# A change to a kernel

A Trainium2 kernel in raw Bass. Each change is traced through the code before it is run; then its result is given, and at the end why.

## The inputs

From the reference program:

~~~python
D_MODEL = 1024
BATCH = 1
SEQ = 256
DEPTH = 1
GDN_HEADS = 8
GDN_HEAD_DIM = 128
GDN_WIDTH = GDN_HEADS * GDN_HEAD_DIM
SSD_HEADS = 16
SSD_HEAD_DIM = 64
SSD_WIDTH = SSD_HEADS * SSD_HEAD_DIM
SSD_GROUPS = 2
SSD_STATE = 128
BC_WIDTH = SSD_GROUPS * SSD_STATE
MIX_WIDTH = GDN_WIDTH + SSD_WIDTH
CONV_K = 7
CHUNK = 64
N_EXPERTS = 16
EXPERT_FF = 512
EC_FACTOR = 2
EPS = 1e-6
DT_MIN = 1e-3
DT_MAX = 0.1
CONV_CH = 3 * GDN_WIDTH + SSD_WIDTH + 2 * BC_WIDTH
GATE_CH = GDN_WIDTH + SSD_WIDTH
SCALAR_CH = 4 * GDN_HEADS + 2 * SSD_HEADS
PROJ_OUT = CONV_CH + GATE_CH + SCALAR_CH
F32 = jnp.float32
DEPTH_2 = 2
BLOCK = 128
NEG = -1e30
MLA_HEADS = 8
MLA_Q_RANK = 256
MLA_KV_RANK = 128
MLA_NOPE = 64
MLA_ROPE = 32
MLA_V = 64
MLA_WIDTH = MLA_HEADS * MLA_V
ROPE_THETA = 10000.0
SWA_HEADS = 8
SWA_KV_HEADS = 2
SWA_GROUP = SWA_HEADS // SWA_KV_HEADS
SWA_HEAD_DIM = 64
SWA_WINDOW = 128
SWA_WIDTH = SWA_HEADS * SWA_HEAD_DIM
SWA_KV_WIDTH = SWA_KV_HEADS * SWA_HEAD_DIM
N_BRANCH = 3
def setup_inputs(seed=0):
    out = dict(first_inputs(seed))
    for name, value in second_inputs(seed + 1).items():
        if name != "x":
            out[name + "_2"] = value
    return out
def setup_inputs(seed=0):
    import zlib
    import numpy as np
    out = dict(_drawn_inputs(seed))
    spreads = {}
    factors = {'conv_b': 3.408,
     'gdn_norm_w': 4.728,
     'ssd_D': 5.606,
     'ssd_norm_w': 3.967,
     'norm2_w': 3.921,
     'b_ada_2': 2.773,
     'g_q_2': 8.0,
     'g_kv_2': 3.103,
     'sink_2': 28.578,
     'lam_k1_2': 8.0,
     'lam_k2_2': 19.842,
     'lam_q2_2': 2.817,
     'g_sub_2': 3.165}
    for name, (base, spread) in spreads.items():
        noise = np.random.default_rng([zlib.crc32(name.encode()), seed]).standard_normal(out[name].shape)
        drawn = base * np.exp(spread * noise) if base else spread * noise
        out[name] = __import__('jax').numpy.asarray(drawn.astype(out[name].dtype))
    for name, factor in factors.items():
        out[name] = (out[name] * factor).astype(out[name].dtype)
    return out
~~~

## The kernel

This version passes the check below. Parts that the changes do not touch are left out, as marked.

~~~python
import math
from contextlib import ExitStack
import concourse.bass as bass
from concourse import mybir
import numpy as np
P = 128
F32 = mybir.dt.float32
F32R = mybir.dt.float32r
ALU = mybir.AluOpType
ACT = mybir.ActivationFunctionType
AX_X = mybir.AxisListType.X
EPS = 1e-6
T = 256
TT = T // P
D = 1024
DK = D // P
# ... lines 17 to 25 left out
NSB = NSC + 2 * GH
SQ = 32
QN = P // SQ
MIX = GATE_CH
MT = MIX // P
NE, CAP, FF = 16, 32, 512
EG = P // CAP
L2 = 2
HM, NOPE, ROPE, VM = 8, 64, 32, 64
QK_M = NOPE + ROPE
HS, KVS, DS = 8, 2, 64
HD, DD = 4, 64
WINDOW = 128
BUCKETS, MAX_DIST = 32, 128
RELS = 2 * T - 1
NEG = -1e30
BRANCH = 512
RQ, RKV = 256, 128
BIAS_W = 3 * P
QT0, KT0, VT0, XT0, BT0, CT0 = 0, 8, 16, 24, 32, 34
PROJ = CONV_CH + GATE_CH + SCAL
BLK = 4096
RING = 5
COLW = 512
HI = 2048
V_N1, V_N2, V_SSD, V_GDN, V_CB = 0, 8, 16, 24, 25
V_CW = P
V_CW_TILE = 3
V_GPRE = 3 * P + CT
V_GQ = V_GPRE + L2 * DK
V_GKV = V_GQ + L2 * 2
V_BADA = V_CB + CT
MODS = 3 * DK
V_GSUB = V_BADA + L2 * MODS
V_C = V_GSUB + L2
class Steps:
    def __init__(self, sem, names):
        self.sem, self.names, self.n = sem, names.split(), 0
    def at(self, name, r=0):
        return r * len(self.names) + self.names.index(name) + 1
    def one(self, name):
        due = self.names[self.n % len(self.names)]
        assert due == name, (due, name)
        self.n += 1
        return 1
def t5_bucket(rel):
    nb = BUCKETS // 2
    exact = nb // 2
    n = np.abs(rel)
    nf = np.maximum(n, 1).astype(np.float32)
    large = exact + (np.log(nf / np.float32(exact)) / np.float32(math.log(MAX_DIST / exact))
                     * np.float32(nb - exact)).astype(np.int32)
    return np.where(rel > 0, nb, 0) + np.where(n < exact, n, np.minimum(large, nb - 1))
LEVELS = (5, 6)
def constants_mixer():
    i = np.arange(P)
    row, col = i[:, None], i[None, :]
    eye = np.eye(P)
    parts = [eye, np.ones((P, P)), col >= row, col <= row,
             np.where(col >= row, 0.0, NEG), np.where(col <= row, 0.0, NEG)]
    for b in LEVELS:
        m = np.where((row // (2 << b) == col // (2 << b)) & (row // (1 << b) % 2 == 1)
                     & (col // (1 << b) % 2 == 0), -1.0, eye)
        parts += [m, m.T]
    parts += [row // SQ == col // SQ]
    return np.stack(parts, 1).astype(np.float32)
def constants_experts():
    return np.broadcast_to(np.arange(1, CAP + 1, dtype=np.float32), (P, CAP)).copy()
def constants_attention():
    pos = np.arange(T, dtype=np.float32)
    inv = np.float32(10000.0) ** (-np.arange(0, ROPE, 2, dtype=np.float32) / np.float32(ROPE))
    ang = (pos[:, None] * inv[None, :]).astype(np.float32)
    cs = np.concatenate([np.cos(ang), np.sin(ang)], 1).astype(np.float32)
    cs = cs.reshape(TT, P, ROPE).transpose(1, 0, 2).reshape(P, TT * ROPE)
    ex = np.eye(P, dtype=np.float32)[::-1]
    rel = np.arange(RELS) - (T - 1)
    hot = np.zeros((P, 2 * T), np.float32)
    hot[t5_bucket(rel), np.arange(RELS)] = 1
    far = np.zeros((P, 2 * T), np.float32)
    far[:HS, :RELS] = np.where(np.abs(rel) <= WINDOW, 0, NEG)
# ... lines 106 to 115 stand in the diff
        plan += [("w_ada_2", l, 0, DK, n * COLW, COLW) for n in range(3 * D // COLW)]
# ... lines 117 to 124 stand in the diff
        for b in range(3):
            section = [("w_in_2", l, 0, DK, c0, n) for c0, n in SECTIONS[b]]
            plan += section if b == 0 else section[1:]
            gate = [("w_in_2", l, 0, DK, GATES0 + b * D + c * COLW, COLW) for c in range(2)]
            latent = [("w_uq_2", l, 0, RQ // P, 0, HM * QK_M), ("w_ukv_2", l, 0, RKV // P, 0, HM * (NOPE + VM))]
            plan += gate[0:1] + latent + gate[1:] if b == 0 else gate
            if b < 2:
                plan.append(("w_in_2", l, 0, DK, *SECTIONS[b + 1][0]))
            plan.append((("w_o_mla_2", "w_o_swa_2", "w_o_diff_2")[b], l, 0, BRANCH // P, 0, D))
        plan += [("w_out_2", l, 0, DK, half * COLW, COLW) for half in range(2)]
    return plan
SPLIT = ("w_in_2", "w_o_mla_2", "w_o_swa_2", "w_o_diff_2", "w_out_2")
SECTIONS = [[(0, 512), (512, 416)], [(928, 512), (1440, 256), (1696, 512)],
            [(2208, 512), (2720, 512), (3232, 512), (3744, 512)]]
GATES0 = 4256
def hybrid_kernel(nc, A, out, scratch):
    plan = stream_plan()
    parts_of = [(n, i, -(-k * w // HI)) for n, (name, _, _, k, _, w) in enumerate(plan) if name in SPLIT
                for i in range(-(-k * w // HI))]
    n1, n2 = (next(n for n, block in enumerate(plan) if block[0] == name) for name in ("w_gate", "w_in_2"))
    slot = [n % 2 if n < n1 else RING if n == n1 + 5 else (n - n1 + (2 if n < n1 + 5 else 1)) % RING if n < n2 else (n - n2) % (RING - 1) for n in range(len(plan))]
    slot = [{4: 0, 0: 4}.get(s, s) if n1 <= n < n2 else s for n, s in enumerate(slot)]
    ctx = ExitStack()
    with ctx:
        def sem(name):
            return ctx.enter_context(nc.semaphore(name))
        def sb(name, *dims, where=None):
            return (where or ctx).enter_context(nc.sbuf_tensor(name, [P, *dims], F32))
        def twin(name, *dims, where=None):
            with ExitStack() as first:
                a = sb(name, *dims, where=first)
            return a, (where or ctx).enter_context(nc.sbuf_tensor(name + "_r", [P, *dims], F32R))
        bank = [ctx.enter_context(nc.psum_tensor(f"bank{i}", [P, 512], F32)) for i in range(8)]
        ring, ring_r = zip(*[twin(f"ring{i}", BLK) for i in range(RING - 1)])
        with ExitStack() as first:
            ring += (sb(f"ring{RING - 1}", BLK, where=first),)
        with ExitStack() as first:
            hq_r = first.enter_context(nc.sbuf_tensor("hq_r", [P, 2, HI], F32R))
        wo_home = [hq_r[:, i // 2, i % 2 * HI // 2:(i % 2 + 1) * HI // 2].rearrange("p (k n) -> p k n", k=2) for i in range(4)]
        qkT = sb("qkT", 2 * HM, T)
        w_hi, w_hi_r = zip(*[twin(f"w_hi{i}", HI) for i in range(2)])
        xres = sb("xres", TT, D)
        xT, xT_r = twin("xT", DK, T)
        cols = sb("cols", 4 * P)
        eye = sb("eye", P)
        small = sb("small", 64)
        ccol = sb("ccol", DK)
        modc = sb("modc", L2 * MODS)
        g_sub = sb("g_sub", L2)
        one32 = sb("one32", 1)
        w_r = sb("w_r", DK, 2 * NE)
        slots = sb("slots", CAP)
        n2_rows = sb("n2_rows", DK)
        with ExitStack() as st:
            tri = sb("tri", 6 + 2 * len(LEVELS) + 1, P, where=st)
            nmask_r, eye_r = (st.enter_context(nc.sbuf_tensor(n, [P, k, P], F32R)) for n, k in (("nmask_r", 4), ("eye_r", 1)))
            brow = sb("brow", NSC, where=st)
            arow = sb("arow", NSC, where=st)
            drow = sb("drow", SH, where=st)
            xnat = sb("xnat", TT, SH * SP_, where=st)
            bnat = sb("bnat", TT, SG * P, where=st)
            sz = sb("sz", TT, NSB, where=st)
            sa = sb("sa", TT, NSB, where=st)
            sl = sb("sl", TT, NSB, where=st)
            dt = sb("dt", TT, NSB, where=st)
            g = sb("g", TT, NSC, where=st)
            gc = sb("gc", TT, NSC, where=st)
            neg_eg = sb("neg_eg", TT, NSC, where=st)
            eg = sb("eg", TT, NSC, where=st)
            ed = sb("ed", TT, NSC, where=st)
            beta = sb("beta", TT, 2 * GH, where=st)
            nbias = sb("nbias", TT, 2 * GH, where=st)
            lnd = sb("lnd", TT, 2 * SH, where=st)
            halves_r, gT_r, hot_r = (st.enter_context(nc.sbuf_tensor(n, [P, *dims], F32R)) for n, dims in (
                ("halves_r", (TT, 2 * NSC)), ("gT_r", (TT, P)), ("hot_r", (NSC,))))
            bed = sb("bed", TT, 2 * GH, where=st)
            dted = sb("dted", TT, NSC, where=st)
            ntmp = sb("ntmp", 2, 512, where=st)
            late_all = sb("late", 4, 512, where=st)
            cT, cT_r = twin("cT", CT, T, where=st)
# ... lines 205 to 251 left out
        with ExitStack() as st:
# ... lines 253 to 255 left out
            hid = sb("hid", 2, FF, where=st)
            hidT = sb("hidT", 2, FF, where=st)
            f_norm = sb("f_norm", D, where=st)
            aff = sb("aff", TT, NE, where=st)
# ... lines 260 to 264 left out
            posn = sb("posn", TT, NE, where=st)
            sel = w_hi_r[0][:, 0:TT * NE * CAP].rearrange("p (t n) -> p t n", t=TT)
            selw = w_hi[0][:, TT * NE * CAP:2 * TT * NE * CAP].rearrange("p (t n) -> p t n", t=TT)
# ... lines 268 to 270 left out
            xsT = sb("xsT", DK, NE * CAP, where=st)
            selwT = sb("selwT", NE // EG, T, where=st)
# ... lines 273 to 275 left out
            same = small[:, 32:32 + NE]
# ... lines 277 to 315 left out
        gmask = {b: tri[:, 6 + 2 * i:8 + 2 * i, :] for i, b in enumerate(LEVELS)}
# ... lines 317 to 331 left out
        def parts(block):
            name, i, k0, nk, c0, n = block
            if isinstance(i, tuple):
                return [A[name][0, e].rearrange("(p k) n -> p (k n)", p=P)[:, k0 * n:(k0 + nk) * n] for e in i]
            return [A[name][i].rearrange("(k p) n -> p k n", p=P)[:, k0:k0 + nk, c0:c0 + n]]
        def arrived(n):
            return 16 * sum(len(parts(plan[m])) for m in range(n + 1) if slot[m] == slot[n])
        def block_free(n):
            if plan[n][0] in SPLIT:
                return hi_read, max(h for h, part in enumerate(parts_of) if part[0] == n) + 1
            return used, sum(block[0] not in SPLIT for block in plan[:n + 1])
# ... lines 343 to 345 left out
        for h, (n, i, m) in enumerate(parts_of):
            name, l, _, _, c0, w = plan[n]
# ... lines 348 to 356 left out
        def part_views(h):
            n, i, m = parts_of[h]
            nk, w = plan[n][3], plan[n][5]
# ... lines 360 to 369 left out
        conv_pe = Steps(sem("conv_pe"), "pair")
# ... lines 371 to 378 left out
        norm_sq = Steps(sem("norm_sq"), "pair")
        norm_pe = Steps(sem("norm_pe"), "pair")
        norm_act = Steps(sem("norm_act"), "pair")
        norm_dve = Steps(sem("norm_dve"), "pair")
# ... lines 383 to 412 left out
        mix_gdn, mix_ssd = Steps(sem("mix_gdn"), "pair"), Steps(sem("mix_ssd"), "mixed")
# ... lines 414 to 421 left out
        n_out = next(n for n, block in enumerate(plan) if block[0] == "w_out")
# ... lines 423 to 437 left out
        gat_pe = Steps(sem("gat_pe"), "k")
        gat_act = Steps(sem("gat_act"), "k")
        sw_pe = Steps(sem("sw_pe"), "bank")
        sw_dve = Steps(sem("sw_dve"), "bank")
        cmb_bank = [bank[i] for i in (6, 3, 7, 0)]
        ex_pe = Steps(sem("ex_pe"), "gate up hT y0 y1")
# ... lines 444 to 510 left out
        def _(sp):
            sp.dma_start(xres[:], A["x"][0].rearrange("(t p) d -> p t d", p=P)).then_inc(load_x, 16)
            sp.dma_start(eye[:], A["tri"][:, 0, :]).then_inc(load_eye, 16)
            for i, (name, at, lo, n) in enumerate(ROW_LOADS):
# ... lines 515 to 523 left out
            for n, (name, _, _, nk, _, w) in enumerate(plan):
# ... lines 525 to 530 left out
                for i, src in enumerate(parts(plan[n])):
                    dst = ring[slot[n]][:, i * nk * w:(i + 1) * nk * w]
                    if not isinstance(plan[n][1], tuple):
# ... lines 534 to 537 left out
                if n == 1:
                    for i in range(2):
                        sp.dma_start(w_r[:, :, i * NE:(i + 1) * NE], A["w_router"][0].rearrange("(k p) e -> p k e", p=P)
# ... lines 541 to 551 left out
        def _(pe):
            taken = [0]
            def take(name):
                n = taken[0]
                taken[0] += 1
                got, _, _, nk, _, w = plan[n]
                assert got == name, (got, name)
                nk *= len(parts(plan[n]))
                pe.wait_ge(landed[slot[n]], arrived(n))
                return ring[slot[n]][:, 0:nk * w].rearrange("p (k n) -> p k n", k=nk)
            pending = []
            def block_read():
                pending.append((used, 1))
# ... lines 565 to 567 left out
            def take_split(name):
                n = taken[0]
                taken[0] += 1
                assert plan[n][0] == name and parts_of[part[0]][:2] == (n, 0), (plan[n], name)
# ... lines 572 to 582 left out
            def mm(o, lhsT, rhs, start=True, stop=True):
                return release(nc.tensor.matmul(o, lhsT, rhs, start=start, stop=stop))
# ... lines 585 to 592 left out
            for i, n in enumerate(ROWS_IN):
# ... lines 594 to 609 left out
            def conv_tiles(pair, w, j):
                b = pair % 4
                if pair >= 4:
                    pe.wait_ge(conv_in.sem, 2 * (pair - 4) + 2)
# ... lines 614 to 617 left out
                last.then_inc(conv_pe.sem, conv_pe.one("pair"))
# ... lines 619 to 628 left out
            for n in range(CONV_CH // COLW):
                w = take("w_in")
# ... lines 631 to 637 left out
                if n == 1:
                    pe.wait_ge(load_tri, 16)
                    pe.wait_ge(front_dve.sem, front_dve.at("g"))
                    for i, m in enumerate(("fw", "bw", "ones")):
# ... lines 642 to 649 left out
                block_read()
# ... lines 651 to 662 left out
            def gate_block(n):
                w = take("w_in")
                for t in range(TT):
                    gate_tile(n, t, w)
                block_read()
# ... lines 668 to 703 left out
            first_gate = take("w_in")
# ... lines 705 to 710 left out
            block_read()
# ... lines 712 to 725 left out
            def ada_rows(n, r):
                w = take("w_ada_2")
# ... lines 728 to 738 left out
                block_read()
# ... lines 740 to 758 left out
            for r in range(GH // 2):
# ... lines 760 to 801 left out
                for s in range(2):
# ... lines 803 to 806 left out
                    for i, (c, d) in enumerate(FIRST):
                        last = mm(q4(D_[s], i), Y[s][:, 2 * c + d, :], vnat[:, c, h * GD:(h + 1) * GD])
                    last.then_inc(p_.sem, p_.one("u"))
                for s in range(2):
# ... lines 811 to 813 left out
                    for i, (c, d) in enumerate(FIRST):
                        last = mm(q4(A_[s], i), knat[:, c, h * GD:(h + 1) * GD], LT[:, h, i, :])
                    last.then_inc(p_.sem, p_.one("S"))
                for s in range(2):
                    h = 2 * r + s
                    p_, d_, a_ = gdn_pe[s], gdn_dve[s], gdn_act[s]
                    pe.wait_ge(a_.sem, a_.at("S", r))
                    for i, (c, d) in enumerate(SECOND):
                        last = mm(q4(B_[s], i), cT[:, KT0 + h, c * P:(c + 1) * P], LT[:, h, 2 + i, :])
                    last.then_inc(p_.sem, p_.one("K2"))
                    for i, (c, d) in enumerate(SECOND):
                        last = mm(q4(D_[s], i), cT[:, QT0 + h, c * P:(c + 1) * P], LT[:, h, 2 + i, :])
                    last.then_inc(p_.sem, p_.one("Q2"))
                for s in range(2):
# ... lines 828 to 830 left out
                    for i, (c, d) in enumerate(SECOND):
# ... lines 832 to 835 left out
                for s in range(2):
# ... lines 837 to 840 left out
                    for c, (f, w_) in enumerate(((0, 3), (2, 1))):
# ... lines 842 to 914 left out
            for k8 in range(2):
                for half in range(2):
                    take("w_out")
# ... lines 918 to 936 left out
                                           (w_high[:, k, :], w_lo[:, k, :]), m == 0, m == MT - 1)
                            if k8 and j == 3:
                                last.then_inc(out_pe.sem, out_pe.one("q"))
                        if k8 == 0 or j < 3:
                            last.then_inc(wo_read, 1)
                    block_read()
            pe.wait_ge(load_router, 64)
            pe.wait_ge(rt_act.sem, rt_act.at("n1"))
            logit_sums(0)
            token_transposes(1)
            logit_sums(1).then_inc(rt_pe.sem, rt_pe.one("sums"))
            pe.wait_ge(rt_dve.sem, rt_dve.at("sums"))
            for t in range(TT):
                last = mm(bank[4][:, t * NE:(t + 1) * NE], work[:, t * P:(t + 1) * P], same)
            last.then_inc(rt_pe.sem, rt_pe.one("logits"))
            pe.wait_ge(rt_dve.sem, rt_dve.at("aff"))
            for t in range(TT):
                last = tr(bank[5][0:NE, t * P:(t + 1) * P], aff[:, t, :])
            last.then_inc(rt_pe.sem, rt_pe.one("affT"))
            pe.wait_ge(rt_dve.sem, rt_dve.at("mask"))
            for t in range(TT):
                last = tr(bank[4][:, t * NE:(t + 1) * NE], seqs[0:NE, t * P:(t + 1) * P])
            last.then_inc(rt_pe.sem, rt_pe.one("posn"))
            def gather(k0):
                for k in range(k0, k0 + 4):
                    if k >= 4:
                        pe.wait_ge(gat_act.sem, k - 3)
                    for t in range(TT):
                        mm(bank[4 + k % 4][:], xn2_hi[:, t, k::DK], sel[:, t, :], t == 0, False)
                    for t in range(TT):
                        if k == 0:
                            pe.wait_ge(rt_pool.sem, t + 1)
                        last = mm(bank[4 + k % 4][:], xn2_r[:, t, k::DK], sel[:, t, :], False, t == TT - 1)
                    last.then_inc(gat_pe.sem, 1)
            pe.wait_ge(rt_dve.sem, rt_dve.at("sel"))
            pe.wait_ge(rt_act.sem, rt_act.at("hi1"))
            gather(0)
            def select_weights():
                pe.wait_ge(rt_dve.sem, rt_dve.at("selw"))
                for i in range(2):
                    for j in range(4):
                        gi, t = 2 * i + j // 2, j % 2
                        last = tr(q4(bank[6 + i], j), selw[:, t, gi * P:(gi + 1) * P])
                    last.then_inc(sw_pe.sem, 1)
            def bias_strip(h):
                if h == 0:
                    pe.wait_ge(table_in, 16)
                    pe.wait_ge(load_flip, 16)
                if h == 1:
                    pe.wait_ge(sw_dve.sem, 1)
                if h >= 2:
                    pe.wait_ge(pre_act.sem, pre_act.at(f"b{h - 2}"))
                nc.tensor.matmul(bank[3 + 3 * (h % 2)][:, 0:BIAS_W], flip, strips[:, h, :], start=True, stop=True
                                 ).then_inc(pre_pe.sem, pre_pe.one(f"b{h}"))
            def modulation_gates():
                pe.wait_ge(pre_dve.sem, pre_dve.at("mod"))
                pe.wait_ge(sw_dve.sem, 2)
                for i in range(4):
                    l, half = i // 2, i % 2
                    if i == 1:
                        pe.wait_ge(pre_act.sem, pre_act.at("b10"))
                    if i >= 2:
                        pe.wait_ge(pre_dve.sem, pre_dve.at(f"g{i - 2}"))
                    for j in range(4):
                        c = l * MODS + 2 * DK + 4 * half + j
                        last = mm(q4(bank[7 if i % 2 == 0 else 3], j), modc[:, c:c + 1].to_broadcast([P, P]), eye[:])
                    last.then_inc(pre_pe.sem, pre_pe.one(f"g{i}"))
            combined = [(i, g) for g in range(NE // EG - 1) for i in range(3)] + [(3, g) for g in range(NE // EG - 1)]
            def combine(i, g):
                t, half = i // 2, i % 2
                return mm(cmb_bank[i][:], selwT[:, g, t * P:(t + 1) * P], ysb[g][:, half * 512:(half + 1) * 512],
                          g == 0, g == NE // EG - 1)
            def combine_next():
                if combined[0] == (0, 0):
                    pe.wait_ge(pre_act.sem, pre_act.at("b11"))
                    pe.wait_ge(pre_dve.sem, pre_dve.at("g3"))
                if combined[0] == (0, NE // EG - 2):
                    pe.wait_ge(ex_dve.sem, ex_dve.at("y0", NE // EG - 2))
                    pe.wait_ge(ex_act.sem, ex_act.at("y1", NE // EG - 2))
                combine(*combined.pop(0))
# ... lines 1017 to 1045 stand in the diff
                for j in range(4):
                    last = tr(q4(bank[2], j), hid[:, gi % 2, j::FF // P])
                last.then_inc(ex_pe.sem, ex_pe.one("hT"))
                pe.wait_ge(ex_act.sem, ex_act.at("hT", gi))
                if gi:
                    pe.wait_ge(ex_dve.sem, ex_dve.at("y0", gi - 1))
                    pe.wait_ge(ex_act.sem, ex_act.at("y1", gi - 1))
                for pair in range(2):
                    for k0 in range(0, FF // P, 2):
                        w = take("w_down")
                        for half in range(2):
                            for k in range(2):
                                for i in range(2):
                                    j = 2 * pair + i
                                    at = (k0 + k) * P + j * CAP
                                    last = mm(bank[4 + half][j * CAP:(j + 1) * CAP, :], hidT[:, gi % 2, at:at + CAP],
                                              w[:, 2 * i + k, half * 512:(half + 1) * 512], k0 + k == 0, k0 + k == FF // P - 1)
                            if pair and k0:
                                last.then_inc(ex_pe.sem, ex_pe.one(f"y{half}"))
                        block_read()
                        if gi == 1:
                            bias_strip(8 + 2 * pair + k0 // 2)
                        if gi == NE // EG - 1:
                            combine_next()
            pe.wait_ge(ex_dve.sem, ex_dve.at("y0", 3))
            pe.wait_ge(ex_act.sem, ex_act.at("y1", 3))
            for i in range(4):
                combine(i, NE // EG - 1).then_inc(cmb_pe.sem, 1)
            xs, os_ = [xT_hi[:], xT_r[:]], [oT_hi[:], oT_r[:]]
            def at(pair, *index):
                return [v[index] for v in pair]
            every = slice(None)
            def job_bank(ahead=0):
                n = pj_pe.n + ahead
                _, j = branch_of(n)
                if j >= 4:
                    pe.wait_ge(pj_act.sem, n - 3)
                return bank_of(n)
            def channel_job(w, n, o):
                for i in range(n // P):
                    for k in range(DK):
                        last = mm3(o[:, i * T:(i + 1) * T], at(w, every, k, slice(i * P, (i + 1) * P)), at(xs, every, k),
                                   k == 0, k == DK - 1)
                last.then_inc(pj_pe.sem, pj_pe.one("job"))
            def gate_sums(w, t, c, o):
                for k in range(DK):
                    last = mm3(o[:, c * T:(c + 1) * T], at(xs, every, k, slice(t * P, (t + 1) * P)), at(w, every, k),
                               k == 0, k == DK - 1)
                if c:
                    last.then_inc(gt_pe.sem, gt_pe.one("group"))
            early = {}
            def gate_early(c, t):
                if (c, t) == (0, 0):
                    take_split("w_in_2")
                if t == 0:
                    early[c] = next_part()
                gate_sums(early[c], t, c, bank[2 + t])
                if t:
                    part_read()
            def normed_transposes(l, t):
                pe.wait_ge(ln_dve.sem, ln_dve.at(f"xn{t}", l))
                for i in range(2):
                    for j in range(4):
                        k = 4 * i + j
                        last = tr(q4(bank[2 * t + i], j), xn3[:, t, k * P:(k + 1) * P])
                    last.then_inc(ln_pe.sem, ln_pe.one(f"x{2 * t + i}"))
            def first_jobs(l, t, sections):
                pe.wait_ge(xs_dve.sem, xs_dve.at(f"x{2 * t}", l))
                if l:
                    pe.wait_ge(w2_dve.sem, w2_dve.at(f"x{t}", l - 1))
                for ws, (kind, lo, n, _, _) in zip(sections, proj_jobs(0)[t]):
                    o = job_bank()
                    if t == 0:
                        m = take_split("w_in_2")
                    else:
                        m = len(ws)
                    for c in range(m):
                        if t == 0:
                            ws.append(next_part())
                        for k in range(DK):
# ... lines 1126 to 1134 left out
            for l in range(L2):
# ... lines 1136 to 1140 left out
                for b in range(3):
# ... lines 1142 to 1177 left out
                    if b == 0:
# ... lines 1179 to 1187 left out
                        w = take("w_uq_2")
# ... lines 1189 to 1195 left out
                        block_read()
                        w = take("w_ukv_2")
# ... lines 1198 to 1203 left out
                        block_read()
# ... lines 1205 to 1214 left out
                            last.then_inc(tq_pe.sem, tq_pe.one("bank"))
# ... lines 1216 to 1288 left out
                        last.then_inc(ot_pe.sem, ot_pe.one("bank"))
# ... lines 1290 to 1306 left out
                        last.then_inc(ot_pe.sem, ot_pe.one("bank"))
# ... lines 1308 to 1333 left out
                        last.then_inc(yt_pe.sem, yt_pe.one("bank"))
# ... lines 1335 to 1353 left out
        def _(act):
# ... lines 1355 to 1385 left out
            def conv_silu(n):
                if n in conv_mine(True):
                    act.wait_ge(conv_pool.sem, conv_mine(True).index(n) + 1)
                else:
                    act.wait_ge(conv_dve.sem, conv_mine(False).index(n) + 1)
# ... lines 1391 to 1408 left out
            for n in range(CT):
# ... lines 1410 to 1419 left out
                if n in conv_mine(True):
                    if conv_mine(True).index(n):
                        act.wait_ge(conv_pool.sem, conv_mine(True).index(n))
# ... lines 1423 to 1482 left out
            for r in range(GH // 2):
# ... lines 1484 to 1507 left out
                    act.wait_ge(p_.sem, p_.at("S", r))
                    f(LT[:, h, 2:4, :], bank[3 * s][:, 0:2 * P].rearrange("p (i n) -> p i n", i=2), ACT.Copy
                      ).then_inc(a_.sem, a_.one("S"))
                for s, h, p_, d_, a_, o_ in each():
                    act.wait_ge(p_.sem, p_.at("Q2", r))
                    for i, (c, d) in enumerate(((1, 0), (0, 1))):
# ... lines 1514 to 1607 left out
            for k in range(DK):
                act.wait_ge(gat_pe.sem, k + 1)
                f(xsT[:, k, :], bank[4 + k % 4][:], ACT.Copy, scale=n2_rows[:, k:k + 1]).then_inc(gat_act.sem, 1)
# ... lines 1611 to 1615 left out
            for gi in range(NE // EG):
# ... lines 1617 to 1619 left out
                act.wait_ge(ex_pe.sem, ex_pe.at("gate", gi))
                if gi >= 2:
                    act.wait_ge(ex_pe.sem, ex_pe.at("hT", gi - 2))
# ... lines 1623 to 1626 left out
                act.wait_ge(ex_pe.sem, ex_pe.at("hT", gi))
# ... lines 1628 to 1631 left out
                act.wait_ge(ex_pe.sem, ex_pe.at("y1", gi))
# ... lines 1633 to 1660 left out
            def latent_squares(t):
                act.wait_ge(pj_act.sem, pj_act.n)
                for i, (lo, n) in enumerate(((0, RQ), (RQ, RKV))):
# ... lines 1664 to 1713 left out
                              ACT.Copy).then_inc(tq_act.sem, tq_act.one("bank"))
# ... lines 1715 to 1738 left out
                          scale=g_sub[:, l:l + 1] if b == 2 else 1.0).then_inc(ot_act.sem, ot_act.one("bank"))
# ... lines 1740 to 1792 left out
                      ).then_inc(yt_act.sem, yt_act.one("bank"))
# ... lines 1794 to 1809 left out
        def _(dve):
# ... lines 1811 to 1830 left out
            for i, n in enumerate(ROWS_IN):
# ... lines 1832 to 1952 left out
            for r in range(GH // 2):
# ... lines 1954 to 1982 left out
                for s, h, p_, d_, a_, o_ in each():
                    dve.wait_ge(p_.sem, p_.at("K2", r))
                    for i, (c, d) in enumerate(((1, 0), (0, 1))):
# ... lines 1986 to 2008 left out
            def delta_gates(i):
# ... lines 2010 to 2015 left out
                last.then_inc(mix_gdn.sem, mix_gdn.one("pair"))
# ... lines 2017 to 2028 left out
                last.then_inc(mixT_dve.sem, mixT_dve.one("bank"))
# ... lines 2030 to 2092 left out
            nc.vector.tensor_reduce(same, eye[:].rearrange("p (j e) -> p e j", j=4)[:, 0:NE, :], AX_X, ALU.add
# ... lines 2094 to 2108 left out
            lg = bank[4][:, 0:TT * NE].rearrange("p (t e) -> p t e", t=TT)
            te = [P, TT, NE]
# ... lines 2111 to 2116 left out
            link(nc.vector.tensor_copy(affT[0:NE, :], bank[5][0:NE, 0:T]))
            src = affT
            for i in range(CAP // 8):
                dst = work if i % 2 == 0 else affT
                link(nc.vector.max(best[0:NE, :], src[0:NE, :]))
                link(nc.vector.match_replace(dst[0:NE, :], best[0:NE, :], src[0:NE, :], -1.0))
                src = dst
            link(ts(work[0:NE, :], src[0:NE, :], 0.0, None, ALU.is_lt))
            link(nc.vector.tensor_tensor_scan(seqs[0:NE, :], ones_t[0:NE, :], work[0:NE, :], 0.0, ALU.mult, ALU.add))
            tt(seqs[0:NE, :], seqs[0:NE, :], work[0:NE, :], ALU.mult).then_inc(rt_dve.sem, rt_dve.one("mask"))
# ... lines 2127 to 2131 left out
            tec = [P, NE, CAP]
            sv = [sel[:, t, :].rearrange("p (e c) -> p e c", e=NE) for t in range(TT)]
# ... lines 2134 to 2137 left out
            for t in range(TT):
                last = tt(selw[:, t, :].rearrange("p (e c) -> p e c", e=NE), sv[t].bitcast(F32),
# ... lines 2140 to 2158 left out
            for gi in range(NE // EG):
                dve.wait_ge(ex_pe.sem, ex_pe.at("up", gi))
# ... lines 2161 to 2169 left out
                dve.wait_ge(ex_pe.sem, ex_pe.at("y0", gi))
# ... lines 2171 to 2221 left out
            for l in range(L2):
                for b in range(3):
                    n_b = 3 * l + b
                    if b == 0:
# ... lines 2226 to 2229 left out
                        for t in range(TT):
                            for i, (lo, n) in enumerate(((0, RQ), (RQ, RKV))):
# ... lines 2232 to 2332 left out
                        ins.then_inc(os_dve.sem, os_dve.one("bank"))
# ... lines 2334 to 2398 left out
        def _(pool):
# ... lines 2400 to 2404 left out
            for i, n in enumerate(conv_mine(True)):
# ... lines 2406 to 2484 left out
            for i, n in enumerate(("q1", "q2", "k1", "k2")):
# ... lines 2486 to 2498 left out
            for q in range(2 * len(parts_of)):
                n = parts_of[q // 2][0]
                raw_, _, hi = piece(q)
                if q % 2 == 0:
# ... lines 2503 to 2508 left out
                    if plan[n][0] == "w_out_2" and home == "q0" or home == "p":
                        pool.wait_ge(un_V.sem, 8 * (3 * plan[n][1] + (3 if home == "q0" else 0)))
                    if home == "g":
                        pool.wait_ge(bo_dve.sem, 12 * plan[n][1])
                nc.gpsimd.tensor_copy(hi, raw_).then_inc(hi_done.sem, hi_done.one("piece"))
_INS = ["x", "norm1_w", "w_in", "conv_w", "conv_b", "gdn_A_log", "gdn_dt_bias", "gdn_norm_w", "ssd_A_log",
        "ssd_dt_bias", "ssd_D", "ssd_norm_w", "w_out", "norm2_w", "w_router", "w_gate", "w_up", "w_down",
# ... lines 2516 to 2541 left out
~~~

## The check

Each version is built for the chip and then run in the instruction-level simulator with its race detector on. The run must end, and the outputs must be finite and agree with the reference within bounds. A version can fail by a data race, a semaphore race, a deadlock, NaN or inf, wrong values, a read of memory that it has not written, or a refusal by the build. The simulator fills memory that was never written with NaN and refuses most reads of bytes that still belong to an earlier tile. The race detector takes semaphore waits and drains, with what follows from them, as order. Queue order serves between TensorE's matmuls and transposes, except in the row-tile case below; on another engine it does not order a compute instruction's write after an earlier compute instruction's read, whatever the distance. It also counts as data races, when nothing orders them, two engines on one PSUM bank and 32-partition quadrant, reads included; two matmuls from different row tiles of one tiling mode into one bank and quadrant; and two Pool instructions in which different Q7 cores both read or both write the same 16 partitions, the cores being counted from each operand's start partition. A wait on an engine's compute instruction covers its earlier compute instructions. Most reads of SBUF or PSUM bytes last written under another tensor's name are refused, padding included.

## Change 1, to the kernel above

~~~diff
--- before.py
+++ after.py
@@ -106,10 +106,10 @@
     return np.concatenate([cs, ex, hot, far], 1).astype(np.float32)
 LAM_INIT = [0.8 - 0.6 * math.exp(-0.3 * l) for l in range(L2)]
 SCALE_M = float(QK_M) ** -0.5
-def pair_order(e):
-    if e == 0:
-        return [(w, k) for k in (0, DK // 2) for w in ("w_gate", "w_up")]
-    return [(w, k) for w in ("w_gate", "w_up") for k in (0, DK // 2)]
+def group_order(g):
+    if g == 0:
+        return [(pair, w, k) for k in (0, DK // 2) for pair in range(2) for w in ("w_gate", "w_up")]
+    return [(pair, w, k) for pair in range(2) for w in ("w_gate", "w_up") for k in (0, DK // 2)]
 def stream_plan():
     plan = [("w_in", 0, 0, DK, n * COLW, COLW) for n in range((CONV_CH + GATE_CH) // COLW)]
     for l in range(L2):
@@ -117,8 +117,7 @@
     for k in range(0, MT, DK):
         plan += [("w_out", 0, k, DK, half * COLW, COLW) for half in range(2)]
     for g in range(NE // EG):
-        for e in range(g * EG, (g + 1) * EG, 2):
-            plan += [(w, (e, e + 1), k, DK // 2, 0, FF) for w, k in pair_order(e)]
+        plan += [(w, (g * EG + 2 * pair, g * EG + 2 * pair + 1), k, DK // 2, 0, FF) for pair, w, k in group_order(g)]
         for e in range(g * EG, (g + 1) * EG, 2):
             plan += [("w_down", (e, e + 1), k, FF // P // 2, 0, D) for k in (0, FF // P // 2)]
     for l in range(L2):
@@ -1017,29 +1016,28 @@
             for gi in range(NE // EG):
                 if gi:
                     pe.wait_ge(ex_dve.sem, ex_dve.at("h", gi - 1))
-                for pair in range(2):
-                    for i_block, (name, k0) in enumerate(pair_order(gi * EG + 2 * pair)):
-                        o = ("w_gate", "w_up").index(name)
-                        w = take(name)
-                        if gi == pair == 0 and i_block in (0, 2):
-                            pe.wait_ge(gat_act.sem, k0 + DK // 2)
-                        for k in range(DK // 2):
-                            for i in range(2):
-                                j = 2 * pair + i
-                                e = gi * EG + j
-                                last = mm(bank[o][j * CAP:(j + 1) * CAP, :], xsT[:, k0 + k, e * CAP:(e + 1) * CAP],
-                                          w[:, i * (DK // 2) + k, :], k0 + k == 0, k0 + k == DK - 1)
-                        block_read()
-                        if gi == pair == 0 and i_block == 1:
-                            gather(4)
-                        if gi == 1:
-                            bias_strip(4 * pair + i_block)
-                        if gi == NE // EG - 1:
-                            combine_next()
-                        if pair and k0:
-                            last.then_inc(ex_pe.sem, ex_pe.one(("gate", "up")[o]))
-                    if gi == 0 and pair == 0:
+                for i_block, (pair, name, k0) in enumerate(group_order(gi)):
+                    o = ("w_gate", "w_up").index(name)
+                    w = take(name)
+                    if gi == 0 and i_block in (0, 4):
+                        pe.wait_ge(gat_act.sem, k0 + DK // 2)
+                    for k in range(DK // 2):
+                        for i in range(2):
+                            j = 2 * pair + i
+                            e = gi * EG + j
+                            last = mm(bank[o][j * CAP:(j + 1) * CAP, :], xsT[:, k0 + k, e * CAP:(e + 1) * CAP],
+                                      w[:, i * (DK // 2) + k, :], k0 + k == 0, k0 + k == DK - 1)
+                    block_read()
+                    if gi == 0 and i_block == 3:
+                        gather(4)
+                    if gi == 0 and i_block == 5:
                         select_weights()
+                    if gi == 1:
+                        bias_strip(i_block)
+                    if gi == NE // EG - 1:
+                        combine_next()
+                    if pair and k0:
+                        last.then_inc(ex_pe.sem, ex_pe.one(("gate", "up")[o]))
                 if gi == 2:
                     modulation_gates()
                 pe.wait_ge(ex_dve.sem, ex_dve.at("h", gi))
~~~

### Trace

1. The diff, in order.
 - `pair_order(e)` becomes `group_order(g)`, which returns eight (pair, name, k) triples for each group.
 - `stream_plan` builds the gate and up blocks from it. This touches block order, and through it the `ring` slots, `landed` and `used`.
 - The two nested PE loops become one loop over eight blocks. It touches banks 0 and 1, `xsT`, the `gat_act` waits, `gather(4)` (banks 4 to 7), `select_weights()` (banks 6 and 7), `bias_strip`, `combine_next`, and the `gate` and `up` increments of `ex_pe`.

2. The order for g=0, by hand: (0,gate,0), (0,up,0), (1,gate,0), (1,up,0), (0,gate,4), (0,up,4), (1,gate,4), (1,up,4). For g of 1 to 3: (0,gate,0), (0,gate,4), (0,up,0), (0,up,4), then the same for pair 1. The old plan had the latter order for every pair except the first. Group 0 alone changes, and each group still has eight blocks.

3. Does the plan name the right experts? The tuple is `(g * EG + 2 * pair, g * EG + 2 * pair + 1)`. With EG=4, g=0, pair=1 gives (2,3), and g=3, pair=1 gives (14,15). PE uses `e = gi * EG + j` with `j = 2 * pair + i`, giving 2,3 and 14,15. The weight index `i * (DK // 2) + k` runs 0..7, matching two parts of nk=4 placed by `i * nk * w`. PE and the plan both call `group_order(gi)`, so names, pairs and k0 agree.

4. Ring slots. From n1 the slots are 2,3,4,0,1, swapped to 2,3,0,4,1, then slot 5 for n1+5, then 2 for n1+6. They depend on position only. Every block is 2*4*512 = 4096 elements, equal to BLK, so each exchanged block fits the same slot. `arrived(n)` counts two parts for every gate or up block, as before. `block_free` counts non-split blocks, and that count is unchanged.

5. Can a load wait on a PE action that has moved behind its own block? `gather(4)` moved from after block 1 to after block 3, so blocks n1+2 and n1+3 must not need it. Their slots 0 and 4 hold earlier weights: slot 0 is used by n%2 blocks before n1. The allocation order also suggests that slot 4 shares bytes with `hq_r`, the home of the `w_out` pieces. Both uses end before the expert loop. `select_weights` moved from after block 3 to after block 5, so n1+4 (slot 1) and n1+5 (slot 5) must not need it. Slot 1 was likewise a `w_out` slot. The buffer and special waits of slot 5 stand in left-out lines and cannot be checked; this remains a small risk.

6. `gat_act` by hand. `gather(0)` precedes the loop, and ACT raises the count to 4 as it fills `xsT` for k=0..3. Block 0 waits for `k0 + DK // 2` = 4. Blocks 1, 2 and 3 have k0=0 and read `xsT[:, 0..3, ...]`, which that wait covers. `gather(4)` then waits for 1,2,3,4, which are already met, and raises `gat_pe` to 8. ACT copies k=4..7, reaching 8. Block 4 waits for 4+4 = 8 before reading k=4..7, and blocks 5 to 7 come after it on the same queue. No read of `xsT` precedes its write, and no cycle forms.

7. Is the column range of pair 1 written that early? ACT writes `xsT[:, k, :]`, all 512 columns. Columns 64:128, for experts 2 and 3, exist with each k.

8. Accumulation in PSUM. Bank 0 now has pair 0's sums open while pair 1 starts at block 2. Outputs are partitions `j * CAP:(j + 1) * CAP`, so 0-31, 32-63, 64-95 and 96-127: one quadrant for each j. The Trainium skill's "PSUM — Partial Sum Buffer" states that a first matmul clears bits in the bank on the quadrants it writes, and that groups in different quadrants of one bank are independent. Block 2's `k0 + k == 0` start clears quadrants 2 and 3 only; blocks 4 and 5 have no start and add onto quadrants 0 and 1. Each quadrant gets its start at k=0 and its stop at k=7. All matmuls contract over 128 partitions, so no different row tiles meet.

9. Does earlier writing of quadrants 2 and 3 meet an old reader? They were first written at block 4, after `gat_act` 8 and `selw`. Now that happens at block 2, after `gat_act` 4, `rt_dve` "sel" and `rt_act` "hi1". The printed routing readers use banks 4 and 5. A 128-partition reader of bank 0 or 1 would also conflict with block 0 or 1, which are no earlier relative to these waits than before. A reader confined to the upper quadrants appears in no printed line.

10. Banks 6 and 7 for `select_weights`. They hold gather results k=6 and k=7 until ACT has copied them. The call is after block 5, and block 4 has waited for `gat_act` 8. This closes both the overwrite and the bank conflict. Placed after block 3 it would have had no such wait.

11. `sel` and `selw` lie in `w_hi`, at elements 0:1024 and 1024:2048, and both are now read later. The next pieces for that memory are of `w_in_2`, whose blocks follow all `w_down` blocks in the plan and so wait on far later ring reads. `xn2_hi` and `xn2_r` are also read later, and their declarations and next writers are left out. A writer ordered by `gat_pe` or any later expert event stays ordered; one ordered only by `used` of block 2 would not. Nothing printed shows such a writer.

12. Order of `ex_pe` increments. Names are "gate up hT y0 y1". In group 0 `pair and k0` holds at block 6 (gate) and block 7 (up). In the others it holds at block 5 (gate) and block 7 (up). The assertion in `one` is met. When gate 0 fires, blocks 0,2,4,6 have filled bank 0 in all four quadrants. Block 7 writes bank 1 while ACT may read bank 0, which are different banks. "TensorE: Matmul & The Clock Gate" states that matmuls complete in program order, so the last matmul stands for the earlier ones.

13. Does a delayed `used` increment stop a load? `block_read` adds to `pending`, which `mm` can release. After block 3 the next `mm` is in `gather(4)`, behind `gat_act` 1, already met. After block 5 the release may come only past the `rt_dve` "selw" wait. `selw` is built from the routing results and is computed before the DVE expert loop. DVE's `up` wait comes later, and PE issues `select_weights` before `up`, so no circle appears.

14. Calls in later groups. `bias_strip(i_block)` gives 0..7, equal to `4 * pair + i_block` of before, and 8..11 follow in the `w_down` loop. `combine_next` runs eight times and then four, for 12 entries in `combined` (9+3). The seventh call, the entry (0,2), has the waits on `y0` and `y1` of group 2, as before. The wait on `ex_dve` "h" for gi-1 stays.

15. Forecast. No fault follows from the printed lines. The riskiest new accesses are the starts of blocks 2 and 3 in banks 0 and 1 beside open sums, closed by the `j * CAP` quadrant slices, and `select_weights` on banks 6 and 7, closed by block 4's wait for `gat_act` 8. What remains is unseen: slot 5's waits and the next writers of `xn2_hi`. The version is expected to pass.

Verdict before the run: it passes the check (chance of passing: 88 in 100).

### Result

The version passed the check.

## Why change 1 passed

A near version failed with a data race:

~~~text
PsumBankConflict: PSUM bank conflict (core 0): Activation READ(bank6) and the earlier PE WRITE(bank6) both use PSUM bank 6, partitions 0-31, and nothing orders them: the earlier instruction is PE instruction #1348 and engine Activation is only synchronized with PE instructions through #1340.
Prior Instruction I-2061 :  PE Matmult out=[dt.float32@bank6_set+384:[[512, 128], [1, 128]]] in=[dt.float32@eye_set:[[128, 128], [1, 128]], dt.float32@w_hi0_set+1664:[[2048, 128], [1, 128]]] start_tensor_calc=True stop_tensor_calc=True is_transpose=True tile_size=(128, 128) tile_position=(0, 0)  update:S[sw_pe]++1
[cut]
~~~

From that version to this one:

~~~diff
--- before.py
+++ after.py
@@ -1031,4 +1031,5 @@
                     if gi == 0 and i_block == 3:
                         gather(4)
+                    if gi == 0 and i_block == 5:
                         select_weights()
                     if gi == 1:
~~~

The fragile place is `select_weights()`. It writes banks 6 and 7, which `gather(4)` has just filled for k=6 and k=7 and which ACT empties with `act.wait_ge(gat_pe.sem, k + 1)`. Its own wait is only `rt_dve.at("selw")`, which says nothing of ACT. In the passing version the call stands under `i_block == 5`. PE has by then passed `pe.wait_ge(gat_act.sem, k0 + DK // 2)` at `i_block` 4, which is 8, so ACT has read both banks.

The near version called it directly after `gather(4)`, under `i_block == 3`, with only `gat_act` 4 waited for. Its message names a PE transpose into bank 6 at +384 from `w_hi0` at +1664. That is i=0, j=3: selw base 1024, t=1, gi=1, the instruction that increments `sw_pe`. The ACT read is likely the k=6 copy into `xsT`: four k=7 matmuls and four transposes would span #1340 to #1348.

The rule comes from the message and the Trainium skill's PSUM page: two engines on one bank and quadrant need an order. The kernel before the change had the call after pair 0, behind the wait for 8 at its `i_block` 2. The interleaved sums are sound because each `j * CAP` slice is its own quadrant, as that page allows.

The trace in hindsight. The forecast was right. Step 10 decided it: block 4's wait for `gat_act` 8 guards banks 6 and 7, and a call after block 3 would lack it, which is what the near run reports. Step 8 closed the other risk, starts beside open sums. Steps 5, 9 and 11 rested on left-out lines: slot 5's waits, any upper-quadrant reader, and the next writers of `xn2_hi`. The pass settles these for the simulator only; a chip was not run.

To carry over. When blocks are reordered around a helper that reuses PSUM banks, find the wait proving that the other engine has emptied those banks and check that it still comes before the helper's first write; a wait on the helper's own input that says nothing of that engine does not serve.
